# A change to a kernel

A Trainium2 kernel in raw Bass. Each change is traced through the code before it is run; then its result is given, and at the end why.

## The inputs

From the reference program:

~~~python
D_MODEL = 1024
BATCH = 1
SEQ = 512
DEPTH = 2
N_Q_HEADS = 8
N_KV_HEADS = 2
HEAD_DIM = 64
Q_GROUP = N_Q_HEADS // N_KV_HEADS
WINDOW = 128
BLOCK = 128
ROPE_THETA = 500000.0
ROT_DIM = HEAD_DIM // 4
ATTN_WIDTH = N_Q_HEADS * HEAD_DIM
KV_WIDTH = N_KV_HEADS * HEAD_DIM
NEG_INF = -1e30
CONV_WIDTH = D_MODEL // 2
CONV_K = 3
SSM_WIDTH = D_MODEL // 2
SSM_GROUP = 16
SSM_GROUPS = SSM_WIDTH // SSM_GROUP
SSM_STATE = 64
DT_MIN = 1e-3
DT_MAX = 1e-1
N_BRANCH = 3
GATE_WIDTH = N_BRANCH * D_MODEL
FFN_HIDDEN = -(-8 * D_MODEL // (3 * 256)) * 256
NORM_EPS = 1e-6
IN_SIZES = (ATTN_WIDTH, KV_WIDTH, KV_WIDTH, CONV_WIDTH, CONV_WIDTH, CONV_WIDTH, SSM_WIDTH, GATE_WIDTH)
IN_COLS = sum(IN_SIZES)
IN_SPLITS = tuple(int(v) for v in np.cumsum(IN_SIZES)[:-1])
DEPTH_2 = 1
V_DIM = 2 * HEAD_DIM
N_HEADS = D_MODEL // V_DIM
D_QK = 2 * N_HEADS * HEAD_DIM
D_V = N_HEADS * V_DIM
D_CONV = D_MODEL
CONV_WIDTH_2 = 31
D_FF = 4 * D_MODEL
N_BRANCH_2 = 2
N_MOD = 6
Q_BLOCK = 128
def setup_inputs(seed=0):
    out = dict(first_inputs(seed))
    for name, value in second_inputs(seed + 1).items():
        if name != "x":
            out[name + "_2"] = value
    return out
def setup_inputs(seed=0):
    import zlib
    import numpy as np
    out = dict(_drawn_inputs(seed))
    spreads = {}
    factors = {'ssm_a_re': 200.0,
     'lambda_q2_2': 8.0,
     'lambda_k2_2': 8.0,
     'b_gate': 4.754,
     'attn_sinks': 3.469,
     'ssm_a_im': 40.224,
     'ssm_b_re': 55.024,
     'ssm_b_im': 55.296,
     'ssm_c_re': 56.288,
     'ssm_c_im': 55.144,
     'ssm_log_dt': 44.096}
    for name, (base, spread) in spreads.items():
        noise = np.random.default_rng([zlib.crc32(name.encode()), seed]).standard_normal(out[name].shape)
        drawn = base * np.exp(spread * noise) if base else spread * noise
        out[name] = __import__('jax').numpy.asarray(drawn.astype(out[name].dtype))
    for name, factor in factors.items():
        out[name] = (out[name] * factor).astype(out[name].dtype)
    return out
~~~

## The kernel

This version passes the check below. Parts that the changes do not touch are left out, as marked.

~~~python
import concourse.bass as bass
from concourse import mybir
from contextlib import ExitStack, contextmanager
import itertools
import math
F32 = mybir.dt.float32
F32R = mybir.dt.float32r
ALU = mybir.AluOpType
ACT = mybir.ActivationFunctionType
AX = mybir.AxisListType
P = 128
T = 512
NB = T // P
D = 1024
KD = D // P
# ... lines 16 to 29 left out
ADA_W = 512
ADA_BLOCKS = 6 * 1024 // ADA_W
HEADS2, VD = 8, 128
TAPS = 31
PAD = TAPS - 1
# ... lines 35 to 56 left out
for _n, _w in (("ident", 128), ("rot1", 128), ("rot2", 128), ("band", 256), ("t", 512), ("cos1", 512), ("sin1", 512),
               ("cos2", 512), ("sin2", 512)):
# ... lines 59 to 68 left out
    def done(self, ins):
        ins.then_inc(self.sem, 1)
        self.k += 1
        self.eng.wait_ge(self.sem, self.base + self.k)
# ... lines 73 to 83 left out
def build(nc, d):
    with ExitStack() as top:
# ... lines 86 to 113 left out
        ps = top.enter_context(nc.psum_tensor("ps", [P, 8, T], F32))
# ... lines 115 to 127 left out
        small_in = sem("small_in")
# ... lines 129 to 153 left out
        before = [0]
        def place(u, turn0):
            return (before[0] + u) % SLOTS, turn0 + (before[0] + u) // SLOTS
        def load_unit(sp, u, src, turn0=0):
# ... lines 158 to 206 left out
        def dve_add_squares(dve, steps, sq, before=0, turn=0):
# ... lines 208 to 212 left out
        def pe_sum(pe, sq, bank, sem_in=None, value=0, n_sq=1):
# ... lines 214 to 220 left out
        def dve_mean(dve, bank, turn, c_mean, width=NB, div=D):
# ... lines 222 to 287 left out
        def keep_busy(pe, u, out, n):
            s, turn = place(u, 0)
            pe.wait_ge(lo_done[s], turn + 1)
            for _ in range(n):
                pe.matmul(out, w_hi[:, s, 0:P], w_hi[:, s, 0:T], start=True, stop=True)
# ... lines 293 to 350 left out
        c7_full = sem("c7_full")
# ... lines 352 to 385 left out
        rope_sin = sem("rope_sin")
# ... lines 387 to 389 left out
        rope_done = sem("rope_done")
# ... lines 391 to 396 left out
        x_renewed = sem("x_renewed")
        h_scaled = sem("h_scaled")
# ... lines 399 to 409 left out
        down_tile = sem("down_tile")
        tile_added = sem("tile_added")
        out_scaled = sem("out_scaled")
        ada_par = sem("ada_par")
        ada_th = sem("ada_th")
        ada_step = sem("ada_step")
        ada_used = sem("ada_used")
        ada_full = sem("ada_full")
        ada_parts = sem("ada_parts")
        ada_kept = sem("ada_kept")
        ada_in = [sem(f"ada_in{k}") for k in range(2)]
        squared, mixed, m1_kept, s_made = lag_full, c_powers, b_powers, lags_done
        t_made, t_round, t_rest = bu_half, bu_full, ssm_x
        piece_hi, piece_used, lo_pool, lo_dve = ssm_y, ssm_y_free, arg_done, frac_done
        pair_in = [trig_done, turns_done]
        d_in = [gelu_in, gelu_th]
# ... lines 426 to 431 stand in the diff
            mean_done, rstd_done, spread, normed, h_hi_done, h_lo_done, x_done, x_done_odd, pair_scaled,
            parts, part_kept]
        in_ffn = [sem("ffn_" + n) for n in (
            'x_ready', 'row_kept', 'scaled', 'next_hi', 'next_square', 'dve_step', 'squares', 'square_sum',
            'sums_done', 'mean_done', 'rstd_done', 'spread', 'normed', 'h_hi_done', 'h_lo_done', 'x_done',
            'x_done_odd', 'pair_scaled', 'parts', 'part_kept')]
        ffn_sems = [s for s in all_sems if s not in slot_sems and s not in mixer_sems]
        spill = nc.dram_tensor("x_spill", (P, KD * T), F32, kind="Internal").ap()
        def first_of_mixer1(l, n):
            p, i = divmod(n, 2)
            return d["w_in"][l, 512 * i:512 * i + 512, IN_U + 256 * p:IN_U + 256 * p + 256]
        def first_of_ffn1(l, n):
            i, c = n % 2, FFN * (n // 2)
            return d["w_ffn_in"][l, 512 * i:512 * i + 512, c:c + 256]
        def first_of_mixer2(n):
            i, c = n % 2, COL2[G2[n // 2][0]]
# ... lines 448 to 451 left out
        def mixer1(l, loaded, rounded, following):
# ... lines 453 to 455 left out
            with ExitStack() as st:
# ... lines 457 to 466 left out
                rot = sb(st, "rot", [P, P])
                trow = sb(st, "trow", [P, NC])
                sin_t = sb(st, "sin_t", [P, T])
# ... lines 470 to 475 left out
                cos_t = m[:, 7, :]
# ... lines 477 to 496 left out
                pt = trig[:, 1, :].rearrange("p (h b q) -> p h b q", h=4, b=2)
# ... lines 498 to 504 left out
                def emptied(eng, gi):
                    eng.wait_ge(acc_free[gi % 2], gi // 2 + 1)
                with nc.Block(no_gpsimd_drain=True) as block:
                    @block.sync
                    def _(sp):
# ... lines 510 to 520 left out
                        for t, src in ((rot[:, :], d["const"][:, CONST["rot1"][0]:CONST["rot1"][1]]),
                                       (trow[:, :], d["const"][:, CONST["t"][0]:CONST["t"][0] + NC]),
                                       (cos_t, d["const"][:, CONST["cos1"][0]:CONST["cos1"][1]]),
                                       (sin_t[:, :], d["const"][:, CONST["sin1"][0]:CONST["sin1"][1]]),
                                       (bT[:, :, :, :], d["bT"][l, :, :, :, :]), (cT[:, :, :, :], d["cT"][l, :, :, :, :]),
                                       (bS, d["bS"][l, :, :, :])):
                            sp.dma_start(t, src).then_inc(small_in, 16)
# ... lines 528 to 558 left out
                    def _(pe):
                        def rotate(i, src):
                            if i >= 2:
                                pe.wait_ge(c7_free, i - 1)
                            pe.matmul(ps[:, 7 - i % 2, :], rot[:, :], src, start=True, stop=True).then_inc(c7_full, 1)
# ... lines 564 to 635 left out
                        def values(a):
                            n, g = ITEMS[a]
                            pe.wait_ge(pt_done, a + 1)
                            for tile in range(2):
                                for b, half in itertools.product(range(0 if n else 1, 2), range(2)):
                                    hh = 2 * half + tile
                                    r = slice(64 * half, 64 * half + 64)
                                    ins = pe.matmul(ps[r, 6, tile * P:(tile + 1) * P],
                                                    vtok[:, n - 1 + b, 64 * g:64 * g + 64], pt[:, hh, b, :],
# ... lines 645 to 651 left out
                        for gi, (name, p) in enumerate(G1):
# ... lines 653 to 661 left out
                            if gi >= 2:
                                emptied(pe, gi - 2)
# ... lines 664 to 685 left out
                            if l == 0 and gi == 2:
                                keep_busy(pe, START1[gi], outs[0], 11)
# ... lines 688 to 720 left out
                            if gi in MATRICES_AT:
                                if MATRICES_AT[gi] == 0:
                                    pe.wait_ge(small_in, 7 * 16)
# ... lines 724 to 726 left out
                            if gi == KV_AT + 2:
                                emptied(pe, KV_AT)
# ... lines 729 to 733 left out
                                ins.then_inc(c7_full, 1)
                            if KV_AT + 3 <= gi <= KV_AT + 4:
                                p0 = gi - KV_AT - 3
                                emptied(pe, KV_AT + 1 + p0)
# ... lines 738 to 740 left out
                    def _(act):
# ... lines 742 to 826 left out
                        def pt_copy(a):
# ... lines 828 to 831 left out
                            act.activation(pt[:, :, b0:, :], src[:, :, b0:, :], ACT.Copy).then_inc(pt_done, 1)
# ... lines 833 to 845 left out
                        for gi, (name, p) in enumerate(G1):
# ... lines 847 to 876 left out
                            if name == "mx" and p:
                                if p == 1:
                                    full(act, at1[("so", 3)])
                                emptied(act, gi - 1)
                                act_next(act, range(2 * p - 2, 2 * p), next_gain, b_hi, [a_hi_32[:, 4, :]] + MS, lambda kt: None)
                            if name in ("q", "cc", "kv"):
# ... lines 883 to 887 left out
                                else:
                                    if name == "cc" and p == 1:
                                        emptied(act, at1[("cx", 0)])
                                    act.activation(q[:, two, :] if name == "q" else cc, src, ACT.Copy).then_inc(done, 1)
                            elif name in ("gc", "ga", "gs"):
                                full(act, gi)
                                dst = {"gc": gconv, "ga": ga[:, two, :], "gs": gs[:, two, :]}[name]
                                if name == "gc" and p:
                                    emptied(act, gi - 1)
                                if name == "ga" and p == 0:
                                    act.wait_ge(ssm_x, SSM_TILES)
                                if name == "gs" and p == 0:
                                    act.wait_ge(ssm_y, SSM_TILES)
                                    emptied(act, at1[("co", 3)])
# ... lines 902 to 907 left out
                            elif name == "cb":
                                emptied(act, gi)
# ... lines 910 to 920 left out
                    def _(dve):
                        step = Count(dve, dve_step)
                        tt, ts, stt = dve.tensor_tensor, dve.tensor_scalar, dve.scalar_tensor_tensor
# ... lines 924 to 935 left out
                        def turn_angles():
                            step.done(ts(NN, TH, 1.0 / TWO_PI, ROUND, ALU.mult, ALU.add))
                            step.done(ts(NN, NN, ROUND, None, ALU.subtract))
                            for c in (PI_HI, PI_MID, PI_LO):
                                step.done(stt(TH, NN, -c, TH, ALU.mult, ALU.add))
                            step.done(ts(TH, TH, 1.0 / TWO_PI, 0.5, ALU.mult, ALU.min))
                            step.done(ts(TAU, TH, -0.5, None, ALU.max))
                            step.done(ts(TH, TAU, 0.25, None, ALU.add))
                            step.done(ts(NN, TH, ROUND, None, ALU.add))
                            pd.done(stt(PHC, NN, ROUND, TH, ALU.subtract, ALU.subtract))
                            step.done(ts(biases[:, :, 0:24], both_layers("b_gate", 24), 0.5, None, ALU.mult))
                            step.done(ts(TAU4, TAU, 4.0, None, ALU.mult))
                            step.done(ts(TH, TAU4, ROUND, None, ALU.add))
                            step.done(ts(TH, TH, ROUND, None, ALU.subtract))
# ... lines 950 to 967 left out
                        def input_factors():
# ... lines 969 to 975 left out
                            step.done(ts(LR, LAM[0][0], -1.0, None, ALU.add))
# ... lines 977 to 1035 left out
                        def scale_u(p):
                            emptied(dve, p)
# ... lines 1038 to 1090 left out
                        pr = Count(dve, prod_ready)
# ... lines 1092 to 1100 left out
                        def states(ct):
# ... lines 1102 to 1106 left out
                            sin2, cos2 = (sines_t[:, f, :, :].unsqueeze(1).to_broadcast(wide) for f in range(2))
                            bu = ps[:, 4:6, :].rearrange("p a t -> p (a t)").rearrange("p (j r c) -> p r j c", j=4, r=2)
                            step.done(tt(cross, bu, sin2, ALU.mult))
                            step.done(tt(bu, bu, cos2, ALU.mult))
# ... lines 1111 to 1117 left out
                            step.done(tt(cross, bu, sin2, ALU.mult))
                            step.done(tt(bu, bu, cos2, ALU.mult))
# ... lines 1120 to 1125 left out
                        def gelu_start(ct):
# ... lines 1127 to 1131 left out
                            step.done(ts(yw, yw, 0.044715, 1.0, ALU.mult, ALU.add))
# ... lines 1133 to 1137 left out
                        def rope_tile(i, src, outs):
                            dve.wait_ge(c7_full, i + 1)
                            step.done(tt(v1, ps[:, 7 - i % 2, :], sin_t[:, :], ALU.mult))
                            step.done(tt(v2, src, cos_t, ALU.mult))
# ... lines 1142 to 1146 left out
                        def softmax(a):
# ... lines 1148 to 1159 left out
                            step.done(ts(att[:, 1, :], att[:, 0, :], -1.0, None, ALU.mult))
# ... lines 1161 to 1172 left out
                        def short_conv(p):
                            for i in range(2):
                                w = [pcol("conv_w", 4 * j + 2 * p + i) for j in range(3)]
                                step.done(ts(conv[:, i, :], z[:, i, 0:T], w[0], None, ALU.mult))
# ... lines 1177 to 1179 left out
                        for gi, (name, p) in enumerate(G1):
# ... lines 1181 to 1201 left out
                            if gi == KV_AT + 3:
                                rope_tile(0, k[:, 0, :], [(k[0:64, 0, :], slice(0, 64)), (k[64:128, 1, :], slice(64, 128))])
                                dve.wait_ge(c7_full, 2)
# ... lines 1205 to 1214 left out
                            if name == "cx":
                                full(dve, gi)
                                emptied(dve, gi - 1)
# ... lines 1218 to 1224 left out
                            elif name == "co":
                                full(dve, gi)
                                emptied(dve, gi - 1)
                                freed(stt(m[:, two, :], gconv, 1.0, src, ALU.add, ALU.mult))
                            elif name in ("ao", "so"):
                                gate = {"ao": ga, "so": gs}[name][:, two, :]
                                full(dve, gi)
                                emptied(dve, at1[({"ao": "ga", "so": "gs"}[name], p)])
# ... lines 1233 to 1235 left out
                                else:
                                    pr.done(tt(m[:, two, :], m[:, two, :], gate, ALU.add))
# ... lines 1238 to 1240 left out
                            elif name == "gl":
                                emptied(dve, gi)
                                pr.done(stt(q[:, 2:4, :], q[:, 0:2, :], 1.0, u[:, two, :], ALU.add, ALU.mult))
# ... lines 1244 to 1252 left out
        def ffn1_first(l, loaded, rounded, following):
# ... lines 1254 to 1268 left out
            with ExitStack() as st:
# ... lines 1270 to 1275 left out
                ada_sums = sb(st, "ada_sums", [P, ADA_BLOCKS * ADA_W])
                c_col = sb(st, "c_col", [P, 3, 8])
                b_ada = sb(st, "b_ada", [P, 4 * ADA_BLOCKS])
# ... lines 1279 to 1281 left out
                with nc.Block(no_gpsimd_drain=True) as block:
                    @block.sync
                    def _(sp):
# ... lines 1285 to 1298 left out
                        def load_ada(block, buf):
                            if not (isinstance(block, int) and block < 2):
                                sp.wait_ge(ada_used, block - 1)
# ... lines 1302 to 1337 left out
                    def _(pe):
# ... lines 1339 to 1362 left out
                                    if i == 0:
                                        pe.wait_ge(hid_lo_done, c)
                                    if i or not (isinstance(c, int) and c == 1):
                                        pe.wait_ge(down_free, 2 * (c - 1) + i)
                                    go_down(c - 1, u + n, turn0, i, 1 - parity)
                                else:
                                    go_up(c, u + n, turn0, up_at.index(n))
                        for n in range(ups):
                            go_up(0, n, 0, n)
                            if n == 0:
                                pe_sum(pe, sq[:, 4:, :], SUM_BANK, square_sum, 1)
                        for c in range(1, peeled):
                            chunk(c, ups + (c - 1) * per, 0, c % 2)
                        with pe.Fori(0, n_rounds) as i:
                            for n in range(2):
                                chunk(2 * i + (peeled + n), first_u + n * per, i * turns, (peeled + n) % 2)
                        chunk(last - 1, last_u - per, 0, (last - 1) % 2)
# ... lines 1380 to 1387 stand in the diff
                        ins.then_inc(ada_parts, 1)
                        pe.wait_ge(hid_lo_done, last)
                        pe.wait_ge(gt_free, last + 1)
                        pe.wait_ge(up_free, last + 1)
                        go_down(last - 1, last_u + ups, 0, 0, (last - 1) % 2, bank=0, stop=False)
                        pe.wait_ge(ada_kept, 3)
                        for at, part in enumerate(of_parts):
                            for m in range(NB):
                                c = 16 * at + NB * m
                                ins = pe.matmul(ps[:, 7, c:c + NB], part[:, m * P:(m + 1) * P], ident[:, 0:P:32],
                                                start=True, stop=True)
                        ins.then_inc(ada_full, 1)
                        pe.wait_ge(hid_lo_done, last + 1)
                        go_down(last, last_u + ups + 1, 0, 0, last % 2, bank=0, start=False)
                        pe.wait_ge(mod_read, 1)
                        go_down(last - 1, last_u + ups + 2, 0, 1, (last - 1) % 2, bank=LAST_DOWN_BANK, stop=False)
# ... lines 1404 to 1458 left out
                    def _(dve):
                        step = Count(dve, dve_step)
                        tt, ts, stt = dve.tensor_tensor, dve.tensor_scalar, dve.scalar_tensor_tensor
# ... lines 1462 to 1468 left out
                        ada_steps, au = Count(dve, ada_step), Count(dve, ada_used)
                        def add_ada(block, buf, turn):
                            out = ada_sums[:, bass.ds(block * ADA_W, ADA_W)]
                            dve.wait_ge(ada_in[buf], 32 * turn + 32)
                            for kt in range(KD):
                                src, w = ada_bufs[buf][:, kt // 4, ADA_W * (kt % 4):ADA_W * (kt % 4) + ADA_W], c_col[:, 2, kt:kt + 1]
                                if kt == 0:
                                    ada_steps.done(ts(out, src, w, None, ALU.mult))
# ... lines 1477 to 1507 left out
                        step.done(ts(c_col[:, 2, :], c_col[:, 1, :], 0.5, None, ALU.mult))
# ... lines 1509 to 1545 left out
        def ffn1_last(l, loaded, rounded, following):
# ... lines 1547 to 1571 left out
            with ExitStack() as st:
# ... lines 1573 to 1592 left out
                with nc.Block(no_gpsimd_drain=True) as block:
# ... lines 1594 to 1888 left out
                    def _(dve):
                        step = Count(dve, dve_step)
                        tt, ts, stt = dve.tensor_tensor, dve.tensor_scalar, dve.scalar_tensor_tensor
# ... lines 1892 to 2009 left out
        def ffn2(hid, act_in, sums_w, raw_d, spare):
# ... lines 2011 to 2105 left out
            def tensor(pe):
# ... lines 2107 to 2130 left out
                    slot = w_slot(p)
                    def of(part, m):
                        b = hid[:, part, s % 2, :, q, :]
                        return b[:, 0:4:3, :] if m == 0 else b[:, 1:3, :]
                    for o in range(4):
                        out = ps[:, first_bank + o, :].rearrange("p (h t) -> p h t", h=2)
                        for m in range(2):
                            at = m * 512 + o * P
                            wh, wl = w_hi[:, slot, at:at + P], w_lo[:, slot, at:at + P]
                            pe.matmul(out, wh, of(0, m), start=start and m == 0, stop=False)
                            pe.matmul(out, wh, of(1, m), start=False, stop=False)
                            ins = pe.matmul(out, wl, of(0, m), start=False, stop=stop and m == 1)
                        if tile_done is not None and o < 3:
                            ins.then_inc(tile_done, 1)
                    ins.then_inc(piece_used, 1)
                h = [(b_hi[:, i, :], b_lo[:, i, :]) for i in range(KD)]
                for u in range(SLOTS):
# ... lines 2148 to 2153 stand in the diff
                for r in range(mixes):
                    if r == 0:
                        pe.wait_ge(th_done, 1)
                    else:
                        pe.wait_ge(mixed, 7 * (r - 1) + C11)
                    product(r, M1)
                    if r == 0:
                        pe.wait_ge(th_done, 2)
                        pe.wait_ge(t_rest, 1)
                    else:
                        pe.wait_ge(mixed, 7 * (r - 1) + C21)
                    product(r, M4)
                    pe.wait_ge(m1_kept, r + 1)
                    product(r, M2)
                    pe.wait_ge(hid_lo_done, halves_by(r))
                    if r == 0:
                        pe.wait_ge(th_done, 4)
# ... lines 2171 to 2377 left out
        UNITS2 = 2 * len(G2)
        at2 = {g: i for i, g in enumerate(G2)}
        COL2 = {"ua": 0, "ub": D, "q": 2 * D, "k": 3 * D, "v": 4 * D, "gc": 5 * D, "ga": 6 * D}
        CONV_AT = 2
        SIDE_TAPS = 6
        FIRST_SIDE = TAPS - SIDE_TAPS
        TAP_BANK = 5
        FIRST_BANK = 4
        LN_AT = 18
        ITEMS2 = [(h, n) for h in range(HEADS2) for n in range(NB)]
        SUM_UNIT = 1.0 / T
        HALVES = 4
        N_STEPS = len(ITEMS2) + 3
        def halves_from(gi, half, values):
            return {divmod(HALVES * gi + half + n, HALVES): v for n, v in enumerate(values)}
        STEPS_AT = {at: [i] for at, i in halves_from(LN_AT + 3, 1, range(N_STEPS)).items()}
        HEADS_AT = halves_from(at2[("cv", 0)], 2, [(0, ), (1, ), (2, 3), (), (4, ), (5, 6), (7, )])
# ... lines 2395 to 2401 stand in the diff
        HEAD_BANK = [4, 6, 4, 6, 5, 7, 4, 6]
        KEEP_AT = {(LN_AT, 1): (0, SUM_BANK), (LN_AT + 1, 3): (1, SUM_BANK), (CV3 - 2, 3): (2, 4), (CV3 - 1, 3): (3, 5)}
        def mixer2(st, loaded, rounded, following):
            h_hi, h_lo = a_hi, a_lo
            q, k, gc = b_hi_32, b_lo_32, c_pair_32
            pr = sb(st, "m_pr", [P, 2, 2, T])
            pt = sb(st, "m_pt", [P, 2, T])
            par = sb(st, "m_par", [P, NP2_COLS])
            small = sb(st, "m_small", [P, 88])
            with ExitStack() as first:
                u = sb(first, "m_u", [P, KD, PAD + T])
                conv = sb(first, "m_conv", [P, KD, T])
                vtok = sb(first, "m_vtok", [P, NB, D])
            hid = sb(st, "f2_hid", [P, 2, 2, 4, 2, 256], F32R)
            act_in = sb(st, "f2_act_in", [P, 4, 2, 256])
            sums_w = sb(st, "f2_sums_w", [P, 2, UNIT])
            raw_d = sb(st, "f2_raw_d", [P, 2, UNIT])
# ... lines 2419 to 2425 stand in the diff
                                                           small[:, 17:18], small[:, 18:22])
            stat = [small[:, 24 + 16 * b:40 + 16 * b] for b in range(2)]
            in_range = small[:, 56:88]
            picks, x_squares = small[:, 56:59], lam_t
            strip_picks = small[:, 60:62]
            weights = vtok[:, 0, 0:32 * KD].rearrange("p (k m) -> p k m", k=KD)
            kept, first_row = pt[:, 0, :], pt[:, 1, :]
            y_weighted = k[:, 2, :]
            ON_POOL = (5, 6, 7)
            MEANS_BANK, FIRST_ROW, SECOND_ROW = 5, SPREAD_BANK, 4
            scaled_in = [ps[:, b, :] for b in (5, 7, 2, 3)]
            first_sums, limits, floors = ([u[:, 2 * i + r, T:T + 16] for r in range(2)] for i in range(3))
            def sum_at(i):
                hd, n = ITEMS2[i]
                at = 4 * n + hd % 4
                return first_sums[hd // 4][:, at:at + 1]
            of_parts = [sq[:, 7, :], sq[:, 0, :], k[:, 0, :], k[:, 1, :]]
            tap_sum, tap_prod = gc[:, 4, :], [gc[:, 5 + m, :] for m in range(3)]
            half_w = pr[:, 1, 1, 256:256 + SIDE_TAPS * KD]
            def pcol(name, i=0, w=1):
                return par[:, P2[name][0] + i:P2[name][0] + i + w]
            def banks(gi):
                return ps[:, 2 * (gi % 2):2 * (gi % 2) + 2, :]
            def full(eng, gi):
                multiplied(eng, 2 * gi + 1)
            def emptied(eng, gi):
                assert not at2[("v", 0)] <= gi < at2[("v", 2)]
                eng.wait_ge(acc_free[gi % 2], gi // 2 + 1 + (2 if gi >= at2[("v", 2)] else 0))
            def v_emptied(eng, p, pair):
                eng.wait_ge(acc_free[pair], at2[("v", 0)] // 2 + p)
            def sync(sp):
# ... lines 2457 to 2463 stand in the diff
                    w = {"cv": d["conv_w_out2"], "wo": d["w_o2"]}.get(name, d["w_in2"])
                    c = COL2.get(name, 0) + 256 * p
                    for i in range(2):
                        if 2 * gi + i >= loaded:
# ... lines 2468 to 2473 stand in the diff
                    if gi == at2[("wo", 0)]:
                        sp.wait_ge(spilled, 16)
                        sp.wait_ge(s_full, len(ITEMS2))
                        sp.dma_start(q[:, :, :].rearrange("p k t -> p (k t)"), spill).then_inc(x_back, 16)
                for n in range(SLOTS):
                    load_unit(sp, UNITS2 + n, following(n))
            def gpsimd(pool):
                pool_steps, roped = Count(pool, pool_step), Count(pool, rope_done)
                summed = Count(pool, tap_summed)
                for un in range(UNITS2 + AHEAD):
                    if un == 0:
                        pool.wait_ge(mean_done, 1)
                        for cols, done in ((slice(NB, 2 * NB), rstd_done), (slice(0, NB), first_root)):
                            pool.tensor_tensor(rstd[:, cols], rstd[:, cols], neg_half[:, cols], ALU.pow)\
                                .then_inc(done, 1)
                    half = (un - 1) // 2 - CONV_AT
# ... lines 2490 to 2499 left out
                    if un % 2 == 1 and 11 <= un // 2 <= 18:
                        i = un // 2 - 11
                        dst = (q if i < 4 else k)[:, 2 * (i % 4):2 * (i % 4) + 2, :]
                        emptied(pool, 8 + i)
                        for o in range(2):
                            pool.wait_ge(rope_sin, 2 * i + o + 1)
                            pool_steps.done(pool.tensor_tensor(dst[:, o, :], dst[:, o, :], cos_t, ALU.mult))
                            roped.done(pool.tensor_tensor(dst[:, o, :], dst[:, o, :], pt[:, o, :], ALU.add))
                    if un == 2 * (LN_AT + 3) + 1:
# ... lines 2509 to 2518 left out
                    if 0 <= t < KD:
                        emptied(pool, at2[("gc", t // 2)])
# ... lines 2521 to 2535 left out
            def tensor(pe):
                keep_busy(pe, 0, banks(0)[:, 0, :], 4)
# ... lines 2538 to 2542 left out
                keep_busy(pe, 0, banks(0)[:, 0, :], 6)
                pe_spread(pe, rstd[:, NB:2 * NB], SPREAD_BANK, rstd_done, 0)
                keep_busy(pe, 0, banks(0)[:, 0, :], 9)
                h = [(h_hi[:, i, :], h_lo[:, i, :]) for i in range(KD)]
                def scores(i):
# ... lines 2548 to 2550 left out
                    else:
                        pe.wait_ge(rope_done, 16)
# ... lines 2553 to 2557 left out
                def probs(i):
# ... lines 2559 to 2562 left out
                    for b in range(n + 1):
                        ins = pe.transpose(ps[:, 6, b * P:(b + 1) * P], pr[:, i % 2, 0, b * P:(b + 1) * P], ident[:, :])
                    ins.then_inc(pt_full, 1)
                def values(i):
# ... lines 2567 to 2570 left out
                    else:
                        pe.wait_ge(ln_ready, KD)
                        emptied(pe, at2[("v", 3)])
                    for b in range(n + 1):
                        ins = pe.matmul(ps[:, 7, 0:P], vtok[:, b, hd * P:(hd + 1) * P],
                                        pt[:, i % 2, b * P:(b + 1) * P], start=b == 0, stop=b == n)
# ... lines 2577 to 2642 left out
                    pe.wait_ge(heads_done, HEADS2)
                    pe.wait_ge(sums_added, 1)
                    pe.wait_ge(squares, 3 * KD - 1)
                    for t in (6, 7):
                        if t == 7:
                            pe.wait_ge(squares, 3 * KD)
                        strip(0, weights[:, t, :], conv[:, t, :], t == 6, t == 7)
                        if t == 6:
                            strip(1, one, conv[:, 0, :], True, True)
                            strip(2, one, ga[:, 0, :], True, False)
                            strip(3, one, y_weighted, True, True)
                        ins = strip(2, gain_post[:, t:t + 1].to_broadcast([P, 32]), ga[:, t, :], False, t == 7)
                    ins.then_inc(parts, 1)
                for gi, (name, p) in enumerate(G2):
                    if gi >= 2 and name != "v":
                        emptied(pe, gi - 2)
                    outs = [banks(gi)[:, 0, :], banks(gi)[:, 1, :]]
# ... lines 2660 to 2666 stand in the diff
                            pe.matmul(ps[:, SPREAD_BANK, :], pick.to_broadcast([P, P]), of_parts[0], start=True, stop=True)\
                                .then_inc(spread, 1)
                        if (gi, half) == (LN_AT + 1, 2):
                            pe.wait_ge(squares, KD)
                            sum_parts(sq, range(KD), SUM_BANK)
                        if (gi, half) == (LN_AT + 2, 0):
                            pe.wait_ge(part_kept, 2)
                            for n in range(NB):
                                ins = pe.matmul(ps[:, SUM_BANK, n:n + 1], of_parts[1][:, n * P:(n + 1) * P], pick,
                                                start=True, stop=True)
                            ins.then_inc(sums_done, 1)
                        if (gi, half) == (LN_AT + 2, 1):
                            pe_spread(pe, rstd, SUM_BANK, rstd_done, 1)
                        i, o = half // 2, half % 2
                        for s in STEPS_AT.get((gi, half), []):
                            slot(s)
                        if (gi, half) == (CV3 - 2, 2):
# ... lines 2684 to 2691 left out
                            spread_head(hd)
                        def ready(kt):
                            if gi == 0:
                                pe.wait_ge(h_lo_done, 4 * i + kt + 1)
                            if name == "cv" and p == 0:
                                pe.wait_ge(prod_lo, 4 * i + kt + 1)
                            if name == "wo" and p == 0:
                                pe.wait_ge(prod_lo, 8 + 4 * i + kt + 1)
                        if name == "v":
                            v_half(gi, half)
                            continue
                        multiply_unit(pe, 2 * gi + i, outs, h[4 * i:4 * i + 4], i == 0, i == 1, only=o, ready=ready,
                                      tile_done=first_tile if name == "wo" and p == 3 and half == 2 else None)
                    if gi == 0:
                        pe.wait_ge(first_root, 1)
                        for n in range(NB):
# ... lines 2708 to 2721 stand in the diff
                pe.wait_ge(part_kept, 5)
                for n in range(NB):
                    ins = pe.matmul(ps[:, MEANS_BANK, 3 * n:3 * n + 3], kept[:, n * P:(n + 1) * P], picks, start=True, stop=True)
# ... lines 2725 to 2730 stand in the diff
                step = Count(act, act_step)
                ahead = [rounded]
                def prefetch(n):
                    while ahead[0] < min(n, UNITS2 + AHEAD):
                        round_unit(act, ahead[0])
                        ahead[0] += 1
                prefetch(SLOTS)
                for kt in range(KD):
                    act.wait_ge(normed, kt + 1)
                    act.activation(h_hi[:, kt, :], sq[:, kt, :], ACT.Identity, bias=mod[:, kt:kt + 1])\
                        .then_inc(h_hi_done, 1)
                pa = Count(act, par_act)
                act.wait_ge(par_dve, 1)
                pa.done(act.activation(lam_t[:, 2:4], lam_t[:, 0:2], ACT.Exp))
                def exps(i):
                    hd, n = ITEMS2[i]
# ... lines 2747 to 2750 left out
                    for c in range(2):
                        ed.done(act.activation(pr[:, i % 2, c, 0:w], ps[:, 4 + c, 0:w], ACT.Exp,
                                               bias=stat[i % 2][:, 2 + c:3 + c],
                                               accum_out=stat[i % 2][:, 5:6] if c else sum_at(i)))
                def pt_copy(i):
# ... lines 2756 to 2758 left out
                    act.activation(pt[:, i % 2, 0:w], ps[:, 6, 0:w], ACT.Copy).then_inc(pt_done, 1)
# ... lines 2760 to 2775 left out
                for gi, (name, p) in enumerate(G2):
# ... lines 2777 to 2801 left out
                    if gi == LN_AT + 1:
# ... lines 2803 to 2878 left out
                round_unit(act, UNITS2 + AHEAD)
# ... lines 2880 to 2892 left out
            def vector(dve):
                step = Count(dve, dve_step)
                tt, ts, stt = dve.tensor_tensor, dve.tensor_scalar, dve.scalar_tensor_tensor
                Count(dve, picks_made).done(tt(strip_picks, ident[:, 0:P:32][:, 0:2], ident[:, 0:P:32][:, 2:4], ALU.add))
                step.done(dve.tensor_reduce(pick, ident[:, 0:P:32], AX.X, ALU.add))
                step.done(ts(pick, pick, 1.0 / D, None, ALU.mult))
                step.done(stt(gain1, mod[:, 8:16], 1.0, norm_gains[:, 1, :], ALU.add, ALU.mult))
                step.done(tt(gain1, gain1, norm_gains[:, 0, :], ALU.mult))
                cm = Count(dve, mean_done)
                dve.wait_ge(sums_done, 1)
                first, second = rstd[:, 0:NB], rstd[:, NB:2 * NB]
                step.done(ts(rstd[:, 0:2 * NB], ps[:, SUM_BANK, 0:2 * NB], 1.0 / D, None, ALU.mult))
                step.done(ts(first, first, EPS, None, ALU.add))
                cm.done(stt(second, first, EPS, second, ALU.mult, ALU.add))
                dve.wait_ge(spread, 1)
                nd = Count(dve, normed)
                for kt in range(KD + 1):
                    if kt < KD:
                        nd.done(stt(sq[:, kt, :], x[:, kt, :], gain1[:, kt:kt + 1], ps[:, SPREAD_BANK, :],
                                    ALU.mult, ALU.mult))
                    if kt:
# ... lines 2914 to 2920 stand in the diff
                pd = Count(dve, par_dve)
                pd.done(dve.tensor_reduce(lam_t[:, 0:2], prod, AX.X, ALU.add))
                step.done(tt(gain_post, mod[:, 16:24], pcol("post_norm1", 0, 8), ALU.mult))
                step.done(stt(ffn_gains[:, 0:8], mod[:, 32:40], 1.0, pcol("pre_norm2", 0, 8), ALU.add, ALU.mult))
                step.done(tt(ffn_gains[:, 8:16], mod[:, 40:48], pcol("post_norm2", 0, 8), ALU.mult))
                step.done(ts(head_gain, pcol("head_norm"), 1.0 - LAM_INIT, None, ALU.mult))
                dve.wait_ge(par_act, 1)
                step.done(tt(neg_lam, lam_t[:, 3:4], lam_t[:, 2:3], ALU.subtract))
                step.done(ts(neg_lam, neg_lam, LAM_INIT, None, ALU.subtract))
                Count(dve, half_w_done).done(ts(half_w, taps_w[:, KD * FIRST_SIDE:KD * TAPS], 0.5, None, ALU.mult))
                dve.wait_ge(h_lo_done, KD)
                step.done(dve.memset(u[:, :, 0:PAD], 0.0))
                dve.wait_ge(first_spread, 1)
                xs = Count(dve, x_scaled)
                for kt in range(KD):
                    xs.done(stt(x[:, kt, :], x[:, kt, :], norm_gains[:, 0, kt:kt + 1], ps[:, FIRST_BANK, :],
# ... lines 2937 to 2940 left out
                def taps(half):
# ... lines 2942 to 2944 left out
                    for j in range(first, last):
                        w = taps_w[:, KD * j + kt:KD * j + kt + 1]
                        src = u[:, kt, j:j + T]
                        if j == 0:
                            step.done(ts(acc, src, w, None, ALU.mult))
# ... lines 2950 to 2966 left out
                def combine(i):
# ... lines 2968 to 2973 left out
                    p1, p2 = pr[:, i % 2, 0, 0:w], pr[:, i % 2, 1, 0:w]
# ... lines 2975 to 2983 left out
                rs = Count(dve, rope_sin)
                gd, ct = Count(dve, glu_done), Count(dve, centred)
                lr, hdn = Count(dve, ln_ready), Count(dve, heads_done)
                def head_means(r, bank):
# ... lines 2988 to 2991 left out
                    step.done(ts(limit, squared, SUM_UNIT ** 2 * 2.0 ** 120, None, ALU.mult))
                    step.done(ts(floor, squared, SUM_UNIT ** 2 * EPS, None, ALU.mult))
                    dve.wait_ge(sums_done, 3 + r)
                    step.done(tt(in_range[:, these], src, limit, ALU.is_lt))
                    step.done(ts(rstd[:, these], src, 2.0 ** 120, 256.0 / VD, ALU.min, ALU.mult))
# ... lines 2997 to 3004 left out
                def cv_taken(gi):
# ... lines 3006 to 3008 left out
                    for o in range(2):
# ... lines 3010 to 3014 left out
                        ins = stt(gc[:, t, :], src[:, o, :], pcol("conv_b_out", t), gc[:, t, :], ALU.add, ALU.mult)
                        if o:
                            ins.then_inc(acc_free[gi % 2], 1)
                            emptied(dve, gi)
                        else:
                            step.done(ins)
                for gi, (name, p) in enumerate(G2):
                    two = slice(2 * p, 2 * p + 2)
                    src = banks(gi)
                    if CONV_AT <= gi < CONV_AT + 16:
                        taps(gi - CONV_AT)
                    if gi == LN_AT:
                        dve.wait_ge(spread, 2)
                        for kt in range(KD):
                            ct.done(tt(conv[:, kt, :], conv[:, kt, :], ps[:, SPREAD_BANK, :], ALU.subtract))
                    if gi == LN_AT + 2:
# ... lines 3031 to 3041 stand in the diff
                                combine(i - 1)
                            if i < len(ITEMS2):
                                maxima(i)
                        for kt in CENTRED_AT.get((gi, half), []):
                            step.done(stt(conv[:, kt, :], conv[:, kt, :], pcol("conv_ln_g", kt),
                                          ps[:, SUM_BANK, :], ALU.mult, ALU.mult))
                            lr.done(ts(conv[:, kt, :], conv[:, kt, :], pcol("conv_ln_b", kt), None, ALU.add))
                        for kt in GATED_AT.get((gi, half), []):
                            dve.wait_ge(ln_th, kt + 1)
                            pready.done(stt(conv[:, kt, :], ln_tanh[:, kt, :], 1.0, conv[:, kt, :], ALU.add, ALU.mult))
                        for kt in PRODUCTS_AT.get((gi, half), []):
                            prod_rest(kt, conv[:, kt, :])
                        if (gi, half) == (CV3 - 1, 0):
                            head_means(0, 6)
                        if (gi, half) == (CV3 - 1, 2):
                            head_roots(0)
# ... lines 3058 to 3068 left out
                        for hd in HEADS_AT.get((gi, half), []):
                            if hd == 0:
                                dve.wait_ge(prod_lo, KD)
                                emptied(dve, at2[("ga", 2)])
                                emptied(dve, at2[("ga", 3)])
                            dve.wait_ge(o_hi, NB * (hd + 1))
                            ts(conv[:, hd, :], att[:, hd, :], 2.0 ** 64, -2.0 ** 64, ALU.min, ALU.max)\
# ... lines 3076 to 3079 left out
                    if name == "ub":
                        emptied(dve, gi - 1)
                        emptied(dve, gi)
# ... lines 3083 to 3085 left out
                    if name == "wo":
                        if p == 0:
# ... lines 3088 to 3091 left out
                            step.done(ts(picks[:, 0:2], picks[:, 0:2], 1.0 / D, None, ALU.mult))
                            step.done(ts(picks[:, 2:3], ident[:, 64:65], 2.0 / D, None, ALU.mult))
# ... lines 3094 to 3102 left out
                        for t in range(2 * p, 2 * p + 2) if p < 3 else ():
                            dve.wait_ge(squares, 2 * KD + t + 1)
                            g, gg = gain_post[:, t:t + 1], weights[:, t, 1:2]
                            if t == 0:
                                step.done(ts(y_weighted, conv[:, t, :], gg, None, ALU.mult))
                                step.done(ts(ga[:, t, :], ga[:, t, :], g, None, ALU.mult))
# ... lines 3109 to 3119 left out
                cm.done(ts(first, means[:, 0, :], EPS, None, ALU.add))
# ... lines 3121 to 3125 left out
                cm.done(ts(second, part, 0.0, EPS, ALU.max, ALU.add))
# ... lines 3127 to 3139 left out
                emptied(dve, len(G2) - 2)
                emptied(dve, len(G2) - 1)
# ... lines 3142 to 3153 left out
            return (sync, gpsimd, tensor, scalar, vector), (hid, act_in, sums_w, raw_d, pr)
# ... lines 3155 to 3183 left out
        with ExitStack() as st:
            mixer, room = mixer2(st, SLOTS, AHEAD, first_of_ffn2)
            ffn = ffn2(*room)
            units_m, units_f = before[0], before[0] + UNITS2
# ... lines 3188 to 3221 left out
def _consts():
# ... lines 3223 to 3233 left out
    for n, rot, theta in ((1, HD // 4, 500000.0), (2, HD, 10000.0)):
        half = rot // 2
        inv = (np.float32(theta) ** (-np.arange(0, rot, 2, dtype=np.float32) / np.float32(rot))).astype(np.float32)
# ... lines 3237 to 3239 left out
        for p in range(P):
            e = p % HD
            if e < rot:
# ... lines 3243 to 3249 left out
        put(f"rot{n}", r)
# ... lines 3251 to 3280 left out
        np.broadcast_to(lambdas, (P, 256))], axis=1)
    ins = {"xT": f["x"][0].T, "par1": np.stack(par1), "par2": par2, "const": _consts(),
           "bT": bT.reshape(DEPTH, P, 2, 4, P), "cT": cT.reshape(DEPTH, P, 2, 4, P),
           "bS": bS.reshape(DEPTH, P, 2, 4 * P),
           "gains": np.concatenate([_cols(f[n][l]) for n in ("norm_mix", "norm_ffn") for l in range(DEPTH)], axis=1)}
    for n in ("w_in", "w_attn_o", "w_conv_o", "w_ssm_glu", "w_ssm_o", "w_mix_o", "w_ffn_in", "w_ffn_out"):
        ins[n] = f[n]
# ... lines 3288 to 3305 left out
~~~

## The check

Each version is built for the chip and then run in the instruction-level simulator with its race detector on. The run must end, and the outputs must be finite and agree with the reference within bounds. A version can fail by a data race, a semaphore race, a deadlock, NaN or inf, wrong values, a read of memory that it has not written, or a refusal by the build. The simulator fills memory that was never written with NaN and refuses most reads of bytes that still belong to an earlier tile. The race detector takes semaphore waits and drains, with what follows from them, as order. Queue order serves between TensorE's matmuls and transposes, except in the row-tile case below; on another engine it does not order a compute instruction's write after an earlier compute instruction's read, whatever the distance. It also counts as data races, when nothing orders them, two engines on one PSUM bank and 32-partition quadrant, reads included; two matmuls from different row tiles of one tiling mode into one bank and quadrant; and two Pool instructions in which different Q7 cores both read or both write the same 16 partitions, the cores being counted from each operand's start partition. A wait on an engine's compute instruction covers its earlier compute instructions. Most reads of SBUF or PSUM bytes last written under another tensor's name are refused, padding included.

## Change 1, to the kernel above

~~~diff
--- before.py
+++ after.py
@@ -426,6 +426,7 @@
         h_kept, lo_down = kdup, lo_dve
         gains_squared, strips, picks_made = mod_read, ada_kept, s_exp
         gate_raised = c7_free
+        turned_in = c7_full
         zeros_made = row_copied
         in_mixer = [
             x_ready, row_kept, scaled, next_hi, next_square, dve_step, squares, square_sum, sums_done,
@@ -1380,8 +1381,10 @@
                         for n in range(ups):
                             go_up(last, last_u + n, 0, n)
                         pe.wait_ge(down_free, 2 * (last - 1))
-                        pe.wait_ge(ada_used, ADA_BLOCKS)
+                        pe.wait_ge(ada_used, ADA_BLOCKS - 1)
                         for b in range(ADA_BLOCKS):
+                            if b == ADA_BLOCKS - 1:
+                                pe.wait_ge(ada_used, ADA_BLOCKS)
                             g = slice(32 * (b % 4), 32 * (b % 4) + 32)
                             ins = pe.matmul(ps[g, 4 + b // 4, :], ones[:, 0:1].to_broadcast([P, 32]),
                                             ada_sums[:, b * T:(b + 1) * T], start=True, stop=True)
@@ -2148,6 +2151,8 @@
                     q, k = divmod(u, 2)
                     def ready(kt):
                         if q == 0:
+                            if (k, kt) in ((0, 1), (0, 2)):
+                                keep_busy(pe, 2, ps[:, 4, :], 3)
                             pe.wait_ge(h_made, 4 * k + kt + 1)
                     multiply_unit(pe, u, [ps[:, 4 * q, :], ps[:, 4 * q + 1, :]], h[4 * k:4 * k + 4], k == 0, k == 1,
                                   ready=ready)
@@ -2395,7 +2400,7 @@
         CV_TAKEN_AT = {(at2[("cv", p + 1)], 1): at2[("cv", p)] for p in range(2)}
         CENTRED_AT = halves_from(LN_AT + 2, 1, [range(n, n + 2) for n in range(0, KD, 2)])
         TANH_AT = halves_from(LN_AT + 2, 2, [range(n, n + 2) for n in range(0, KD, 2)])
-        GATED_AT = halves_from(LN_AT + 2, 3, [range(n, n + 2) for n in range(0, KD, 2)])
+        GATED_AT = halves_from(LN_AT + 3, 1, [range(n, n + 2) for n in range(0, KD, 2)])
         PRODUCTS_AT = halves_from(at2[("ga", 3)], 2, [range(n, n + 2) for n in range(0, KD, 2)])
         CV3 = at2[("cv", 3)]
         SPREADS_AT = {(CV3 - 1, 3): range(0, 2), (CV3, 0): range(2, 4), (CV3, 3): range(4, 8)}
@@ -2419,7 +2424,7 @@
             ga = sq = ln_tanh = u[:, :, 0:T]
             att = x
             cos_t, sin_t = pr[:, 0, 0, :], pr[:, 0, 1, :]
-            rot, taps_w = pr[:, 1, 0, 0:P], pr[:, 1, 1, 0:TAPS * KD]
+            taps_w = pr[:, 1, 1, 0:TAPS * KD]
             tmp, lambdas = pt[:, 0, :], pt[:, 1, 0:4 * HD]
             glu_a, glu_b = q[:, 0:2, :], q[:, 2:4, :]
             gain1, gain_post, neg_lam, head_gain, lam_t = (small[:, 0:8], small[:, 8:16], small[:, 16:17],
@@ -2457,7 +2462,7 @@
                 sp.dma_start(par[:, :], d["par2"][:, 0:NP2_COLS]).then_inc(small_in, 16)
                 for t, n in ((taps_w, "conv_w"), (lambdas, "lambdas")):
                     sp.dma_start(t, d["par2"][:, P2[n][0]:P2[n][1]]).then_inc(small_in, 16)
-                for t, n in ((rot, "rot2"), (cos_t, "cos2"), (sin_t, "sin2")):
+                for t, n in ((cos_t, "cos2"), (sin_t, "sin2")):
                     sp.dma_start(t, d["const"][:, CONST[n][0]:CONST[n][1]]).then_inc(small_in, 16)
                 def group(gi):
                     name, p = G2[gi]
@@ -2468,6 +2473,14 @@
                             load_unit(sp, 2 * gi + i, w[512 * i:512 * i + 512, c:c + 256])
                 for gi in range(len(G2)):
                     group(gi)
+                    i = gi - 11
+                    if 0 <= i < KD:
+                        src = (q if i < 4 else k)[:, 2 * (i % 4):2 * (i % 4) + 2, :]
+                        emptied(sp, 8 + i)
+                        if i:
+                            sp.wait_ge(rope_done, 2 * i)
+                        for at in range(0, P, 32):
+                            sp.dma_start(pt[at:at + 32, :, :], src[at ^ 32:(at ^ 32) + 32, :, :]).then_inc(turned_in, 16)
                     if gi == 3:
                         sp.wait_ge(x_scaled, KD)
                         sp.dma_start(spill, x[:, :, :].rearrange("p k t -> p (k t)")).then_inc(spilled, 16)
@@ -2660,7 +2673,6 @@
                     for half in range(HALVES):
                         if (gi, half) == (LN_AT, 0):
                             pe.wait_ge(conv_done, 16)
-                            pe.wait_ge(rope_sin, 16)
                             sum_parts(conv, range(KD), SUM_BANK)
                         if (gi, half) == (LN_AT, 2):
                             pe.wait_ge(part_kept, 1)
@@ -2708,14 +2720,6 @@
                             ins = pe.matmul(ps[:, FIRST_BANK, n * P:(n + 1) * P],
                                             rstd[:, n:n + 1].to_broadcast([P, P]), ident[:, :], start=True, stop=True)
                         ins.then_inc(first_spread, 1)
-                    if 9 <= gi <= 16:
-                        src = (q if gi < 13 else k)[:, 2 * ((gi - 9) % 4):2 * ((gi - 9) % 4) + 2, :]
-                        emptied(pe, gi - 1)
-                        if gi > 9:
-                            pe.wait_ge(rope_sin, 2 * (gi - 9))
-                        for o in range(2):
-                            ins = pe.matmul(ps[:, 6 + o, :], rot, src[:, o, :], start=True, stop=True)
-                        ins.then_inc(c7_full, 1)
                 wo_sums()
                 emptied(pe, len(G2) - 2)
                 keep_busy(pe, UNITS2, ps[:, 0, :], 2)
@@ -2725,6 +2729,7 @@
                 ins.then_inc(sums_done, 1)
                 keep_busy(pe, UNITS2, ps[:, 0, :], 5)
                 pe_spread(pe, rstd[:, 0:NB], FIRST_ROW, rstd_done, 4)
+                keep_busy(pe, UNITS2, ps[:, 0, :], 3)
                 pe_spread(pe, rstd[:, NB:2 * NB], SECOND_ROW, rstd_done, 5)
                 keep_busy(pe, UNITS2, ps[:, 0, :], 10)
             def scalar(act):
@@ -2914,7 +2919,10 @@
                         dve.wait_ge(h_hi_done, kt)
                         stt(h_lo[:, kt - 1, :], sq[:, kt - 1, :], mod[:, kt - 1:kt], h_hi[:, kt - 1, :].bitcast(F32),
                             ALU.add, ALU.subtract).then_inc(h_lo_done, 1)
-                dve.wait_ge(small_in, 96)
+                dve.wait_ge(small_in, 80)
+                for c in range(2):
+                    first_half = sin_t[64 * c:64 * c + 32, :]
+                    step.done(ts(first_half, first_half, -1.0, None, ALU.mult))
                 lam = lambdas.rearrange("p (a b c) -> p a b c", a=2, b=2)
                 prod = tmp[:, 0:2 * HD].rearrange("p (a c) -> p a c", a=2)
                 step.done(tt(prod, lam[:, :, 0, :], lam[:, :, 1, :], ALU.mult))
@@ -3031,11 +3039,9 @@
                         dve_mean(dve, SUM_BANK, 1, cm, div=1.0)
                         dve.wait_ge(spread, 3)
                     if 10 <= gi <= 17:
-                        dve.wait_ge(c7_full, gi - 9)
+                        dve.wait_ge(turned_in, 64 * (gi - 9))
                         for o in range(2):
-                            if gi > 10:
-                                dve.wait_ge(rope_done, 2 * (gi - 11) + o + 1)
-                            rs.done(tt(pt[:, o, :], ps[:, 6 + o, :], sin_t, ALU.mult))
+                            rs.done(tt(pt[:, o, :], pt[:, o, :], sin_t, ALU.mult))
                     for half in range(HALVES):
                         for i in STEPS_AT.get((gi, half), []):
                             if 1 <= i <= len(ITEMS2):
~~~

### Trace

1. The hunks, in order.
   - `turned_in = c7_full`: an alias, no new semaphore.
   - `ffn1_first` PE: waits `ada_used` at `ADA_BLOCKS - 1`, then at the full count before the last block; banks 4 to 6.
   - `ffn2` PE: `keep_busy(pe, 2, ps[:, 4, :], 3)` before kt 1 and kt 2 of unit 0; bank 4, `w_hi`, `lo_done`.
   - `GATED_AT`: starts at (LN_AT + 3, 1) = (21, 1) instead of (20, 3).
   - `rot` and its DMA go away; five `small_in` DMAs remain.
   - SP: four DMAs per i write `pt` from `q` or `k`, 16 each on `turned_in`.
   - PE: loses `rope_sin` 16 at LN_AT and the rotation matmuls in banks 6 and 7.
   - PE tail: three more dummies in bank 0.
   - DVE: waits 80, negates parts of `sin_t`, and multiplies `pt` in place.

2. Does the count on `turned_in` come out? SP at gi = 11 (i = 0) issues four DMAs, 64. DVE at gi = 10 waits `64 * (gi - 9)` = 64. Middle: SP at gi = 15 (i = 4) brings 320, and DVE at gi = 14 waits 320. Last: gi = 18 (i = 7) gives 512, and DVE at gi = 17 waits 512. Can completions of two batches mix, against the Trainium skill's DMA page, where in-flight DMAs sharing a semaphore make an intermediate count ambiguous? Batch i waits `rope_done` 2i. Pool reaches it only after `rope_sin` 2i, which DVE signals after seeing 64i. One batch is in flight, and every wait asks for its full total. The old PE counts went from 1 to 8 on this semaphore, so it begins at zero here.

3. Who owns `pt`? Its second half was `lambdas`, its first `tmp`. Could the i = 0 DMAs overwrite them while DVE reads? SP at gi = 3 waits `x_scaled` KD, and DVE makes those after the lambda products and their reduction. That closes the first trip. On later trips Pool's read of `pt[:, o, :]` precedes `rope_done`, on which SP waits. DVE's in-place write precedes Pool through `rope_sin`. Ordered.

4. The source tile: `emptied(sp, 8 + i)` covers the filling of `q` or `k` exactly as Pool's own wait does. Pool multiplies `dst` by the cosine only after `rope_sin`, which follows the full DMA count, so the DMA reads precede the overwrite. The same `q` already takes a DMA from the F32 `spill`, so SP makes no cast. Each AP has dim 0 of 32 partitions and in-row later dims; PSUM is not involved.

5. Values of the turn: at = 0, 32, 64, 96 take source partitions 32, 0, 96, 64. That swaps 32-partition halves inside each 64-wide head. DVE negates `sin_t` on 0:32 and 64:96, the first half of each head, as `half = rot // 2` with rot = 64 suggests. The filled entries of `rot2` are left out, so the sign is not settled by print. `step.done` orders the negation before use.

6. `small_in`: `par`, `taps_w`, `lambdas`, `cos_t`, `sin_t` make 5 × 16 = 80, equal to the new wait.

7. Can SP's new waits cycle? DVE at gi = 10 waits for a DMA issued after `group(11)`, whose units 22 and 23 need older slots. Printed PE work on the q and k groups waits on `emptied(gi - 2)`, not on the rope. For i = 1, SP waits `rope_done` 2 from Pool at un = 23; unit 23 was loaded in `group(11)`, before the DMAs. At the end, PE at gi = 18 waits `conv_done` 16, and `taps(15)` precedes the DVE rope wait at gi = 17. The rope wait at gi = 16 needs `group(17)`, issued before PE's gi = 18 wait matters. The slot count is left out; no cycle shows.

8. Removed `pe.wait_ge(rope_sin, 16)`: it kept rope reads of banks 6 and 7 ahead of later PE writes. No rope read of PSUM remains, and `scores` still waits `rope_done` 16 before `pr` and `pt` are reused for attention.

9. `ada_used`: blocks 0 to 10 are read after 11 increments and block 11 after 12. `load_ada` waits `ada_used` at block - 1, and the blocks go in order. No work between the two waits feeds DVE's last block. Closed.

10. `GATED_AT`: the DVE trips move to (21, 1), (21, 2), (21, 3), (22, 0). `ln_th` is made from (20, 2), and `PRODUCTS_AT` begins only in the last `ga` group. ACT's waits on the gated products are left out; nothing printed makes one early.

11. Tail dummies: three more matmuls into bank 0 follow five into the same bank on the same engine, after the same waits; no new reader comes between.

12. `ffn2` dummies: for u = 0, q = 0, k = 0. PE waits `h_made` 1, multiplies kt 0 into banks 0 and 1 if `multiply_unit`, which is left out, takes each kt through both outputs, then runs three matmuls into `ps[:, 4, :]` and waits `h_made` 2. It repeats that before `h_made` 3. Is bank 4 idle then? The mixer's last spread is `pe_spread(pe, rstd[:, NB:2 * NB], SECOND_ROW, rstd_done, 5)`, with `SECOND_ROW` = 4. It is the spread second root, the norm needed for the ffn input.

13. Who reads that row, and until when? Before the change PE's next write to bank 4 was unit 2 (q = 1, bank `4 * q` = 4), behind `h_made` 8. All eight tiles were then made. `first_row = pt[:, 1, :]` gives the first row an SBUF home; no such name exists for the second. `scaled_in` uses banks 5, 7, 2, 3, which avoid 0 and 1 (unit 0's outputs) and 4 (the row). Four staging banks for eight tiles mean that late tiles are scaled only after early ones have been consumed. The consumer lines are left out, so a copy of the row elsewhere is not excluded.

14. If the row is read per tile, `h_made` 1 or 2 says nothing of reads for tiles 3 to 7. The `lo_done` wait inside `keep_busy` concerns only weights. PE would then write bank 4 over all four quadrants while VectorE reads it. The Trainium skill's PSUM page calls two engines on one bank and quadrant a collision, and the dummy product would also replace the row.

15. Weighing: the DMA rotation, counts and removed waits close in print. The `ffn2` dummies on bank 4 are the open fault: PE overwrites `SECOND_ROW` after one finished tile, where the earlier code waited for eight. The forecast is a data race on that bank, with a pass left possible because the readers are not printed.

Verdict before the run: it fails with a data race (chance of passing: 36 in 100).

### Result

The version failed with a data race.

~~~text
PsumBankConflict: PSUM bank conflict (core 0): DVE READ(ps) and the earlier PE WRITE(ps) both use PSUM bank 4, partitions 0-31, and nothing orders them: the earlier instruction is PE instruction #10584 and engine DVE is only synchronized with PE instructions through #10568.
Prior Instruction I-18267 :  PE Matmult out=[dt.float32@ps_set+2048:[[4096, 128], [1, 512]]] in=[dt.float32r@sb_w_hi_set+2048:[[4096, 128], [1, 512]], dt.float32r@sb_w_hi_set+2048:[[4096, 128], [1, 128]]] start_tensor_calc=True stop_tensor_calc=True tile_size=(128, 128) tile_position=(0, 0) 
Current Instruction I-23042 : DVE TensorScalarPtr wait:S[x_renewed]>=3 out=[dt.float32@ps_set+1024:[[4096, 128], [1, 512]]] in=[dt.float32@sb_x_set+1024:[[4096, 128], [1, 512]], dt.float32@sb_mod_set+34:[[48, 128], [1, 1]], dt.float32@ps_set+2048:[[4096, 128], [1, 512]]] op0=AluOpType.mult reverse0=False op1=AluOpType.mult reverse1=False apply_transpose=False is_tensor_scalar_addr=False is_scalar_tensor_tensor=True is_tensor_tensor_scan=False negate_second_output=False  update:S[h_scaled]++1
~~~

## Trying a fix

Steps 12 to 14 found this fault. The PE write at `ps_set+2048` is a dummy into bank 4; DVE reads that row to scale tile 2 (`sb_x_set+1024`) into bank 2 after `x_renewed` 3. The repair needs dummies in a bank without readers: bank 1, before unit 0's second output starts.

~~~diff
--- before.py
+++ after.py
@@ -2150,11 +2150,12 @@
                 for u in range(SLOTS):
                     q, k = divmod(u, 2)
-                    def ready(kt):
-                        if q == 0:
-                            if (k, kt) in ((0, 1), (0, 2)):
-                                keep_busy(pe, 2, ps[:, 4, :], 3)
-                            pe.wait_ge(h_made, 4 * k + kt + 1)
-                    multiply_unit(pe, u, [ps[:, 4 * q, :], ps[:, 4 * q + 1, :]], h[4 * k:4 * k + 4], k == 0, k == 1,
-                                  ready=ready)
+                    for part in ({"only": 0}, {"only": 1}) if u == 0 else ({},):
+                        def ready(kt):
+                            if q == 0:
+                                if part.get("only") == 0 and kt in (1, 2):
+                                    keep_busy(pe, 2, ps[:, 1, :], 3)
+                                pe.wait_ge(h_made, 4 * k + kt + 1)
+                        multiply_unit(pe, u, [ps[:, 4 * q, :], ps[:, 4 * q + 1, :]], h[4 * k:4 * k + 4], k == 0, k == 1,
+                                      ready=ready, **part)
                 for r in range(mixes):
                     if r == 0:
~~~

Unit 0 first accumulates only in bank 0, so the dummies before kt 1 and kt 2 can use bank 1; its own product then starts there afresh. Bank 4 is again first written behind `h_made` 8. `mixer2` already splits a unit by `only=0` and `only=1`. The risk is that the body of `multiply_unit` is left out and might release the unit twice, or that a value error in the new rotation was hidden. A pass is more likely. Chance of passing: 77 in 100.

The patched version passed the check.

The pass confirms that bank 1 serves for the dummies once unit 0 runs output by output. It does not show that the split through `only` was needed, since `multiply_unit` is left out. The fault is cured: bank 4 keeps the row until `h_made` 8. Dummies into bank 0 before kt 0 would lie outside the gaps before kt 1 and kt 2. The patched version was not run on a chip.

## Why change 1 failed

The rule is the check's: two engines on one PSUM bank and quadrant need an order, reads included. The PSUM page of the Trainium skill bears this out for the chip: a TensorE write and a VectorE read there at the same time raise `PSUM_COLLISION`. A dummy that lands before a read also replaces the row, so a chip could be harmed too. Before the change, unit 2 stood in PE's queue behind unit 1's wait for `h_made` 8, which protected the row; unit 2 has no such wait of its own, since `ready` waits only for `q == 0`.

The trace in hindsight. The deciding steps are 13 and 14: they tied `SECOND_ROW` to unread tiles and recalled the former wait.

Step 14 names tiles 3 to 7; the message names tile 2, whose read the dummies' waits left open as well.

Step 12's "multiplies kt 0 into banks 0 and 1" rests on `multiply_unit`, which is left out; the patched version fixes the order itself through `only`, so its pass does not settle that reading.

Steps 13 and 14 left open whether the row was copied elsewhere; the message settles that DVE reads it from PSUM while scaling. The patched version keeps the rotation and the other changes, so the sign left open in step 5 and the gate timing in step 10 are settled for the simulator.

To carry over. When filler matmuls are added between waits on a per-tile count, check that waits order them against every access by another engine to the bank and quadrants they write, including reads, for the later tiles, of a row left by the preceding phase.
